# A change to a kernel

A Trainium2 kernel in raw Bass. Each change is traced through the code before it is run; then its result is given, and at the end why.

## The inputs

From the reference program:

~~~python
D_MODEL = 1024
BATCH = 1
SEQ = 512
DEPTH = 1
N_HEADS = 8
HEAD_DIM = 64
V_DIM = 2 * HEAD_DIM
QK_WIDTH = N_HEADS * 2 * HEAD_DIM
ATTN_WIDTH = N_HEADS * V_DIM
Q_BLOCK = 128
SSM_WIDTH = D_MODEL // 2
SSM_GROUP = 16
SSM_GROUPS = SSM_WIDTH // SSM_GROUP
SSM_STATE = 64
DT_MIN = 1e-3
DT_MAX = 1e-1
D_FF = 4 * D_MODEL
N_BUCKETS = 32
MAX_DISTANCE = 128
EPS = 1e-6
IN_WIDTH = 2 * QK_WIDTH + ATTN_WIDTH + SSM_WIDTH + 2 * D_MODEL
SPLITS = [QK_WIDTH, 2 * QK_WIDTH, 2 * QK_WIDTH + ATTN_WIDTH,
          2 * QK_WIDTH + ATTN_WIDTH + SSM_WIDTH,
          2 * QK_WIDTH + ATTN_WIDTH + SSM_WIDTH + D_MODEL]
kernel_name = 'hybrid_diffattn_s5_gated_block'
~~~

The reference program's inputs, by name, type and shape:

~~~text
x: float32 [1, 512, 1024]
g_mix: float32 [1, 1024]
w_in: float32 [1, 1024, 5632]
lambda_q1: float32 [1, 64]
lambda_k1: float32 [1, 64]
lambda_q2: float32 [1, 64]
lambda_k2: float32 [1, 64]
subln_g: float32 [1, 128]
rel_bias: float32 [32, 8]
ssm_a_re: float32 [1, 32, 64]
ssm_a_im: float32 [1, 32, 64]
ssm_log_dt: float32 [1, 32]
ssm_b_re: float32 [1, 32, 64, 16]
ssm_b_im: float32 [1, 32, 64, 16]
ssm_c_re: float32 [1, 32, 16, 64]
ssm_c_im: float32 [1, 32, 16, 64]
ssm_d: float32 [1, 512]
w_glu: float32 [1, 512, 2048]
w_out: float32 [1, 1024, 1024]
g_mlp: float32 [1, 1024]
w1: float32 [1, 1024, 4096]
w2: float32 [1, 4096, 1024]
g_final: float32 [1024]
~~~

## The kernel

This version passes the check below. Parts that the changes do not touch are left out, as marked.

~~~python
import math
from contextlib import ExitStack
import numpy as np
import concourse.bass as bass
from concourse import mybir
from concourse.alu_op_type import AluOpType as ALU
ACT = mybir.ActivationFunctionType
F32 = mybir.dt.float32
F32R = mybir.dt.float32r
P = 128
SEQ, D_MODEL = 512, 1024
N_HEADS, HEAD_DIM, V_DIM = 8, 64, 128
SSM_WIDTH, SSM_GROUP, SSM_GROUPS, SSM_STATE = 512, 16, 32, 64
D_FF = 4096
N_BUCKETS, MAX_DISTANCE = 32, 128
EPS = 1e-6
LAM_INIT = 0.8 - 0.6 * math.exp(-0.3 * 0)
MASKED = -1e30
TOK = SEQ // P
KT = D_MODEL // P
UT = SSM_WIDTH // P
PAIRS = SSM_GROUPS // 2
HALF = SEQ // 2
BIAS_W = 640
BLOCKS = N_HEADS * TOK
RING = 4
U_SSM, U_V, U_GA, U_QK, U_GS, U_GLU, U_OUT, U_MLP = 0, 4, 12, 20, 36, 44, 52, 60
N_UNITS = U_MLP + 64
COL_Q, COL_K, COL_V, COL_U, COL_GA, COL_GS = 0, 1024, 2048, 3072, 3584, 4608
B_SCORE, B_WT, B_O, B_QK, B_Y, B_BU, B_T = 0, 2, 3, 4, 5, 6, 4
# ... lines 31 to 38 left out
def build(nc, x, g_mix, w_in, lambda_q1, lambda_k1, lambda_q2, lambda_k2, subln_g, rel_bias,
# ... lines 40 to 43 left out
    at = {"next": base}
    def sb(name, shape, dt=F32, offset=None):
        size = 4 * int(np.prod(shape[1:]))
        if offset is None:
            offset = at["next"]
            at["next"] += (size + 31) // 32 * 32
        at[name] = offset
        return nc.alloc_sbuf_tensor_at(name, list(shape), dt, offset=offset)
    def sem(name):
        return ctx.enter_context(nc.semaphore(name))
    ident = sb("ident", [P, P])
    hT_hi = sb("hT_hi", [P, KT, SEQ], F32R)
    hT_lo = sb("hT_lo", [P, KT, SEQ], F32R)
# ... lines 57 to 59 left out
    mixA = sb("mixA", [P, TOK, D_MODEL])
    V = sb("V", [P, TOK, D_MODEL])
    uT = sb("uT", [P, UT, SEQ])
    E_re = sb("E_re", [P, PAIRS, HALF])
    BT = sb("BT", [P, 2, 2, UT, P])
    CT = sb("CT", [P, PAIRS, 2, 2, 32])
    E_im = sb("E_im", [P, PAIRS, HALF])
    rt = sb("rt", [P, 4, SEQ])
    st = sb("st", [P, 2, SEQ])
    qT = sb("qT", [P, 2, SEQ])
    kT = sb("kT", [P, 2, SEQ])
    bias = sb("bias", [P, 2, SEQ])
    Pm = sb("Pm", [P, 2, 2, SEQ])
    wT = sb("wT", [P, 2, SEQ])
    mag = sb("mag", [P, 5, PAIRS])
    coef = sb("coef", [P, 2, 2, PAIRS])
    pw = sb("pw", [P, 2, 2, PAIRS])
    pwt = sb("pwt", [P, 4, PAIRS])
    cols = sb("cols", [P, 2 * KT + UT])
# ... lines 79 to 86 stand in the diff
    rinv = sb("rinv", [P, 8, 2])
    cfac = sb("cfac", [P, 2, 1])
    nlam = sb("nlam", [P, 4])
    osq = sb("osq", [P, V_DIM])
    eps_t = sb("eps_t", [P, 1])
    halfpi = sb("halfpi", [P, 1])
    assert at["next"] <= nc.sbuf_usable_end, (at["next"], nc.sbuf_usable_end)
    pt = at["qT"]
    prm = sb("prm", [PAIRS, 20, P], offset=pt)
    b_nat = sb("b_nat", [P, 2, PAIRS, SSM_GROUP], offset=pt + 10240)
    c_nat = sb("c_nat", [P, 2, UT, 2, SSM_STATE], offset=pt + 12288)
    c_pk = sb("c_pk", [P, 2, PAIRS, SSM_GROUP], offset=pt + 16384)
    oneh = sb("oneh", [N_BUCKETS, BIAS_W], offset=pt + 18432)
    frow = sb("frow", [N_HEADS, BIAS_W], offset=pt + 20992)
    lamv = sb("lamv", [P, 2, 2, HEAD_DIM], offset=at["rt"] + 11264)
    cols_nat = sb("cols_nat", [2 * KT + UT, P], offset=pt + 23552)
    bb = sb("bb", [P, 2, PAIRS, 32], offset=at["rt"])
    bt = sb("bt", [P, 4, PAIRS, SSM_GROUP], offset=at["rt"] + 4096)
    rb = sb("rb", [N_BUCKETS, N_HEADS], offset=at["rt"] + 8192)
# ... lines 106 to 134 stand in the diff
    gates_done = sem("gates_done"); zt_used = sem("zt_used")
    cols_turned = sem("cols_turned"); cols_copied = sem("cols_copied")
    prep = sem("prep"); lam_dots = sem("lam_dots"); args_ready = sem("args_ready"); prm_ready = sem("prm_ready"); prm_copied = sem("prm_copied"); prep_act = sem("prep_act"); prm_turned = sem("prm_turned")
    table = sem("table"); bb_ready = sem("bb_ready"); bb_turned = sem("bb_turned")
    BT_ready = sem("BT_ready"); c_turned = sem("c_turned"); c_packed = sem("c_packed")
    bu_ready = sem("bu_ready"); bu_read = sem("bu_read"); ssm_step = sem("ssm_step")
    y_ready = sem("y_ready"); y_done = sem("y_done"); gelu_done = sem("gelu_done")
    gT_hi_done = sem("gT_hi_done"); gT_lo_done = sem("gT_lo_done")
    qk_copied = sem("qk_copied")
    score_ready = sem("score_ready"); score_read = sem("score_read"); nmax_ready = sem("nmax_ready")
    exp_done = sem("exp_done"); att_step = sem("att_step"); wT_ready = sem("wT_ready")
    wT_copied = sem("wT_copied"); pv_done = sem("pv_done"); o_squared = sem("o_squared")
    o_gated = sem("o_gated"); rsub_step = sem("rsub_step"); mixed_done = sem("mixed_done")
    f_relu = sem("f_relu"); f_hi_done = sem("f_hi_done")
    f_sq = sem("f_sq"); f_lo_done = sem("f_lo_done"); out_ready = sem("out_ready")
    NAT_OUT, NAT_END = 2 * TOK, 12 * TOK
# ... lines 151 to 155 left out
    def unit_source(u):
# ... lines 157 to 164 left out
        if u < U_GLU:
            return row_unit(w_in, 256 * ((u - U_GS) % 4), COL_GS + 512 * ((u - U_GS) // 4))
        if u < U_OUT:
            c = (u - U_GLU) // 2
            return row_unit(w_glu, 256 * ((u - U_GLU) % 2), (1 - c % 2) * D_MODEL + 512 * (c // 2))
        if u < U_MLP:
            return row_unit(w_out, 256 * ((u - U_OUT) % 4), 512 * ((u - U_OUT) // 4))
        kind, quarter = MLP_ORDER[(u - U_MLP) // 8]
        n = (u - U_MLP) % 8
        if kind == "up":
            return col_unit(w1, 1024 * quarter + P * n)
        return row_unit(w2, 1024 * quarter + 256 * (n % 4), 512 * (n // 4))
    MLP_ORDER = [("up", 0), ("up", 1), ("down", 0), ("up", 2), ("down", 1), ("up", 3), ("down", 2), ("down", 3)]
    def last_unit(c):
# ... lines 179 to 184 left out
        if c < 10:
            return U_GLU + 2 * (c - 6) + 1
        if c < 12:
            return U_OUT + 4 * (c - 10) + 3
        step = MLP_ORDER.index(("down", (c - 12) // 2))
        return U_MLP + 8 * step + 4 * ((c - 12) % 2) + 3
    def wait_rows(eng, c, t):
        if t < TOK - 1:
            eng.wait_ge(nat_ready, (TOK - 1) * c + t + 1)
        else:
            eng.wait_ge(unit_used, last_unit(c) + 1)
# ... lines 196 to 202 stand in the diff
            dst = raw[:, u % RING, :]
            src = unit_source(u)
            sp.dma_start(dst.rearrange("p (k n) -> p k n", k=src.shape[1]), src).then_inc(raw_in[u % RING], 16)
        def load_bias(h):
            if h >= 2:
                sp.wait_ge(score_read, 2 * TOK * (h - 1))
            else:
                sp.wait_ge(BT_ready, 4)
                sp.wait_ge(c_packed, 4)
                sp.wait_ge(table, 1)
                sp.wait_ge(frow_done, 16)
            src = bass.AP(frow_dram.tensor, h * P * BIAS_W + P - 1, [[BIAS_W - 1, P], [1, SEQ]])
            sp.dma_start(bias[:, h % 2, :], src).then_inc(bias_in[h % 2], 16)
        for u in range(N_UNITS):
# ... lines 217 to 219 left out
                load_bias(1)
            if U_QK + 6 <= u < U_QK + 6 + 2 * (N_HEADS - 2) and u % 2 == 0:
                load_bias((u - U_QK - 6) // 2 + 2)
            if u == U_OUT:
# ... lines 224 to 236 stand in the diff
        nc.gpsimd.memset(eps_t[:, :], EPS).then_inc(tiles_set, 1)
        nc.gpsimd.memset(halfpi[:, :], math.pi / 2).then_inc(tiles_set, 1)
        pool.wait_ge(ident_set, 1)
        nc.gpsimd.affine_select(out=ident[:, :], in_=ident[:, :], compare_op=ALU.not_equal, fill=1.0,
                                base=0, pattern=[[-1, P]], channel_multiplier=1).then_inc(ident_set, 1)
        nc.gpsimd.memset(bb[:, :, :, :], 0.0).then_inc(tiles_set, 1)
        nc.gpsimd.memset(CT[:, :, :, :, :], 0.0).then_inc(tiles_set, 1)
        nc.gpsimd.memset(E_re[:, :, 0:1], 1.0).then_inc(tiles_set, 1)
        nc.gpsimd.memset(E_im[:, :, 0:1], 0.0).then_inc(tiles_set, 1)
        for u in range(N_UNITS):
            pool.wait_ge(w_hi_done, u + 1)
            nc.gpsimd.tensor_tensor(w_lo[:, u % RING, :], raw[:, u % RING, :],
                                    w_hi[:, u % RING, :].bitcast(F32), ALU.subtract).then_inc(w_lo_done, 1)
    @block.scalar
# ... lines 251 to 263 stand in the diff
                         (bass.AP(lambda_k2.tensor, 0, [[0, P], [1, HEAD_DIM]]), lamv[:, 1, 1, :]),
                         (rel_bias, rb[:, :]), (onehot, oneh[:, :]),
                         (ssm_b_re[0].rearrange("(i two) s h -> (two s) i h", two=2), b_nat[:, 0, :, :]),
                         (ssm_b_im[0].rearrange("(i two) s h -> (two s) i h", two=2), b_nat[:, 1, :, :]),
# ... lines 268 to 271 left out
            act.dma_start(dst, src).then_inc(consts_in, 16)
        def split_hi(u):
            if u >= N_UNITS:
                return
            act.wait_ge(raw_in[u % RING], 16 * (u // RING + 1))
# ... lines 277 to 319 stand in the diff
            act.wait_ge(unit_used, U_SSM + u + 1)
            nc.scalar.activation(uT[:, u, :], ps[:, u, :], ACT.Identity).then_inc(u_copied, 1)
        def copy_c():
            for ri in range(2):
                act.wait_ge(c_turned, ri + 1)
                for g2 in range(2):
                    rows = slice(64 * g2, 64 * g2 + 64)
                    src = ps[rows, 4 + ri, :].rearrange("p (t j g h) -> p (t j) g h", t=UT, g=2, h=SSM_GROUP)
                    nc.scalar.activation(c_pk[rows, ri, :, :], src[:, :, g2, :], ACT.Identity).then_inc(c_packed, 1)
        def copy_bb(half):
            for n in (2 * half, 2 * half + 1):
                act.wait_ge(bb_turned, n + 1)
                nc.scalar.activation(BT[:, n // 2, n % 2, :, :].rearrange("p t s -> p (t s)"),
                                     ps[:, 6 + n % 2, :], ACT.Identity).then_inc(BT_ready, 1)
        for u in range(U_V, U_QK):
            split_hi(u + 2)
# ... lines 336 to 341 left out
            if last:
                for t in range(TOK):
                    wait_rows(act, c, t)
                    if c < 2:
                        nc.scalar.activation(V[:, t, 512 * c:512 * c + 512], ps[:, t, :],
                                             ACT.Identity).then_inc(nat_copied, 1)
                    else:
                        if c == 2:
                            act.wait_ge(table, 1)
                        nc.scalar.activation(mixA[:, t, 512 * (c - 2):512 * (c - 1)], ps[:, t, :], ACT.Tanh,
                                             scale=0.5).then_inc(nat_copied, 1)
        def copy_qk(v):
# ... lines 354 to 360 left out
            dst = (qT, kT)[v % 2][:, h % 2, :]
            nc.scalar.activation(dst, ps[:, B_QK, :], ACT.Identity,
                                 scale=(HEAD_DIM ** -0.5 if v % 2 == 0 else 1.0)).then_inc(qk_copied, 1)
        def exps(n):
            L = P * (n % TOK + 1)
            act.wait_ge(nmax_ready, n + 1)
            for m in range(2):
                nc.scalar.activation(Pm[:, n % 2, m, 0:L], Pm[:, n % 2, m, 0:L], ACT.Exp,
                                     bias=nmx[:, n % 2, m:m + 1],
                                     accum_out=sums[:, n % 2, m:m + 1]).then_inc(exp_done, 1)
        def copy_wT(n):
# ... lines 372 to 375 left out
            nc.scalar.activation(wT[:, n % 2, 0:L], ps[:, B_WT, 0:L], ACT.Identity).then_inc(wT_copied, 1)
        def square_o(h):
            act.wait_ge(pv_done, TOK * (h + 1))
            for i in range(TOK):
# ... lines 380 to 382 left out
                nc.scalar.activation(osq[:, :], ps[:, B_O, P * i:P * i + P], ACT.Square,
                                     scale=rinv[:, n % 8, 0:1],
                                     accum_out=ssq[:, i, h:h + 1]).then_inc(o_squared, 1)
        for v in range(2):
            split_hi(U_QK + v + 2)
            copy_qk(v)
        for n in range(BLOCKS + 2):
            h, i = n // TOK, n % TOK
            if n < BLOCKS:
                exps(n)
                if i % 2 == 0 and h < N_HEADS - 1:
                    split_hi(U_QK + 2 * (h + 1) + i // 2 + 2)
            if 1 <= n <= BLOCKS:
                copy_wT(n - 1)
            if i % 2 == 1 and h < N_HEADS - 1:
# ... lines 398 to 400 left out
        for u in range(U_GS, U_GLU):
            split_hi(u + 2)
            c = 4 + (u - U_GS) // 4
            if (u - U_GS) % 4 == 3:
                for t in range(TOK):
                    wait_rows(act, c, t)
                    nc.scalar.activation(mixS[:, t, 512 * (c - 4):512 * (c - 3)], ps[:, t, :], ACT.Tanh,
                                         scale=0.5).then_inc(nat_copied, 1)
        act.wait_ge(o_squared, BLOCKS)
        nc.scalar.activation(ssq[:, :, :], ssq[:, :, :], ACT.Sqrt, bias=eps_t[:, :],
                             scale=1.0 / V_DIM).then_inc(rsub_step, 1)
        for k in range(UT):
            act.wait_ge(y_done, k + 1)
            nc.scalar.activation(uT[:, k, :], uT[:, k, :], ACT.Gelu_apprx_tanh).then_inc(gelu_done, 1)
        for k in range(UT):
            act.wait_ge(gelu_done, k + 1)
            nc.scalar.activation(gT_hi[:, k, :], uT[:, k, :], ACT.Identity).then_inc(gT_hi_done, 1)
# ... lines 418 to 423 stand in the diff
                    wait_rows(act, c, t)
# ... lines 425 to 442 stand in the diff
                u = U_MLP + 8 * step + n
                split_hi(u + 2)
                if kind == "up":
                    act.wait_ge(unit_used, u + 1)
# ... lines 447 to 449 left out
                    nc.scalar.activation(fr[:, f % 2, :], ps[:, B_T + f % 4, :], ACT.Relu).then_inc(f_relu, 1)
                    act.wait_ge(f_relu, f + 1)
                    if quarter >= 2 and n == 0:
                        act.wait_ge(unit_used, U_MLP + 8 * (MLP_ORDER.index(("down", quarter - 2)) + 1))
# ... lines 454 to 465 stand in the diff
        def link(ins):
            steps[0] += 1
            ins.then_inc(prep, 1)
        def settle():
            dve.wait_ge(prep, steps[0])
        TT, TS, STT = nc.vector.tensor_tensor, nc.vector.tensor_scalar, nc.vector.scalar_tensor_tensor
        def turn_lo(g, k, gain):
            dve.wait_ge(hT_hi_done, KT * g + k + 1)
            src, hi = ps[:, B_T + k % 4, :], hT_hi[:, k, :].bitcast(F32)
            if gain is None:
                ins = TT(hT_lo[:, k, :], src, hi, ALU.subtract)
            else:
# ... lines 478 to 507 stand in the diff
        link(TS(nlam[:, 0:1], nlam[:, 0:1], -LAM_INIT, None, ALU.add))
        def prow(i):
            return prm[:, i, :]
        A_RE, A_IM, A_DT, TH, MAG, COS, SIN, TURNS, RED, ABS, LR, LI, DEN, T0, T1, CR, CI = range(17)
        dt_b = dtt[:, 1, :].unsqueeze(2).to_broadcast([PAIRS, 2, SSM_STATE])
# ... lines 513 to 516 left out
        settle()
# ... lines 518 to 521 left out
        link(TS(prow(TURNS), prow(TH), 1.0 / (2 * math.pi), BIG, ALU.mult, ALU.add))
        settle()
        link(TS(prow(TURNS), prow(TURNS), -BIG, None, ALU.add))
        settle()
        link(STT(out=prow(RED), in0=prow(TURNS), scalar=-C1, in1=prow(TH), op0=ALU.mult, op1=ALU.add))
        settle()
        link(STT(out=prow(RED), in0=prow(TURNS), scalar=-C2, in1=prow(RED), op0=ALU.mult, op1=ALU.add))
        settle()
        link(STT(out=prow(RED), in0=prow(TURNS), scalar=-C3, in1=prow(RED), op0=ALU.mult, op1=ALU.add))
        settle()
        TS(prow(RED), prow(RED), 3.1415925, -3.1415925, ALU.min, ALU.max).then_inc(args_ready, 1)
        dve.wait_ge(args_ready, 2)
        STT(out=prow(ABS), in0=prow(RED), scalar=-1.0, in1=prow(RED), op0=ALU.mult,
# ... lines 535 to 537 left out
        settle()
        link(TT(prow(DEN), prow(T0), prow(T1), ALU.add))
        settle()
        link(nc.vector.reciprocal(prow(DEN), prow(DEN)))
        dve.wait_ge(prep_act, 5)
# ... lines 543 to 560 left out
        nc.vector.sem_inc(prm_ready, 1)
        dve.wait_ge(prm_turned, 1)
        nc.vector.tensor_copy(mag[:, :, :].rearrange("p a i -> p (a i)"), ps[:, 7, 0:5 * PAIRS]).then_inc(prm_copied, 1)
        dve.wait_ge(prm_copied, 1)
        def coef_b(half):
# ... lines 566 to 569 left out
            else:
                dve.wait_ge(tiles_set, 3)
# ... lines 572 to 576 left out
            for ri in range(2):
                for g2 in range(2):
                    rows, cols = slice(64 * g2, 64 * g2 + 64), slice(16 * g2, 16 * g2 + 16)
                    TT(bb[rows, ri, :, cols], bt[rows, 2 * ri, :, :], bt[rows, 2 * ri + 1, :, :],
                       (ALU.subtract, ALU.add)[ri]).then_inc(bb_ready, 1)
# ... lines 582 to 585 left out
        dve.wait_ge(tiles_set, 6)
        dve.wait_ge(turned, KT)
# ... lines 588 to 630 left out
        for g2 in range(2):
            rows, cols = slice(64 * g2, 64 * g2 + 64), slice(16 * g2, 16 * g2 + 16)
# ... lines 633 to 638 left out
        nc.vector.sem_inc(table, 1)
# ... lines 640 to 642 left out
        def ssm_part(i, part):
# ... lines 644 to 657 left out
            elif part == 1:
                done(2)
                TT(t[0], t[0], t[1], ALU.add).then_inc(ssm_step, 1)
# ... lines 661 to 663 left out
                for k in range(2):
                    done(5 + k)
                    nc.vector.tensor_tensor_scan(rt[:, 2 * k + 1, :], decay, rt[:, 2 * k, :], 0.0,
                                                 ALU.mult, ALU.add).then_inc(ssm_step, 1)
# ... lines 668 to 676 left out
            else:
# ... lines 678 to 680 left out
                TT(s[1], s[1], t[3], ALU.add).then_inc(ssm_step, 1)
        def y_skip(ut):
            dve.wait_ge(y_ready, 4 * ut + 4)
            STT(out=uT[:, ut, :], in0=uT[:, ut, :], scalar=d_col[:, ut:ut + 1], in1=ps[:, B_Y, :],
                op0=ALU.mult, op1=ALU.add).then_inc(y_done, 1)
# ... lines 686 to 690 left out
        def gate_a(c):
            for t in range(TOK):
                dve.wait_ge(nat_copied, TOK * (2 + c) + t + 1)
                g = mixA[:, t, 512 * c:512 * c + 512].rearrange("p (h v) -> p h v", v=V_DIM)
                STT(out=g, in0=g, scalar=1.0, in1=gsub[:, :].unsqueeze(1).to_broadcast([P, 4, V_DIM]),
                    op0=ALU.add, op1=ALU.mult).then_inc(gates_done, 1)
# ... lines 697 to 700 left out
        def pre(n):
# ... lines 702 to 707 left out
            for m in range(2):
                nc.vector.tensor_tensor_reduce(
                    out=Pm[:, n % 2, m, 0:L], in0=ps[:, B_SCORE + m, 0:L],
                    in1=bias[:, h % 2, SEQ - L:SEQ], scale=1.0, scalar=-3e38,
                    op0=ALU.add, op1=ALU.max, accum_out=mx[:, n % 2, m:m + 1]).then_inc(score_read, 1)
            dve.wait_ge(score_read, 2 * n + 2)
            TS(nmx[:, n % 2, :], mx[:, n % 2, :], -1.0, None, ALU.mult).then_inc(nmax_ready, 1)
        def post(n):
            L = P * (n % TOK + 1)
            dve.wait_ge(exp_done, 2 * n + 2)
            nc.vector.reciprocal(rinv[:, n % 8, :], sums[:, n % 2, :]).then_inc(att_step, 1)
# ... lines 719 to 722 left out
            STT(out=Pm[:, n % 2, 0, 0:L], in0=Pm[:, n % 2, 1, 0:L], scalar=cfac[:, n % 2, :],
                in1=Pm[:, n % 2, 0, 0:L], op0=ALU.mult, op1=ALU.add).then_inc(att_step, 1)
        def gate_o(h):
            dve.wait_ge(o_squared, TOK * (h + 1))
            for i in range(TOK):
                n = TOK * h + i
                g = mixA[:, i, V_DIM * h:V_DIM * h + V_DIM]
                STT(out=g, in0=ps[:, B_O, P * i:P * i + P], scalar=rinv[:, n % 8, 0:1], in1=g,
                    op0=ALU.mult, op1=ALU.mult).then_inc(o_gated, 1)
        dve.wait_ge(gates_done, 2 * TOK)
        for n in range(BLOCKS + 2):
            h, i = n // TOK, n % TOK
            if n < BLOCKS:
# ... lines 736 to 742 left out
        def gate_s(c):
            for t in range(TOK):
                dve.wait_ge(nat_copied, TOK * (4 + c) + t + 1)
                g = mixS[:, t, 512 * c:512 * c + 512]
                TS(g, g, 0.25, 0.25, ALU.mult, ALU.add).then_inc(gates_done, 1)
# ... lines 748 to 752 left out
        for k in range(UT):
            dve.wait_ge(gT_hi_done, k + 1)
            TT(gT_lo[:, k, :], uT[:, k, :], gT_hi[:, k, :].bitcast(F32), ALU.subtract).then_inc(gT_lo_done, 1)
        for half in range(2):
            cols = slice(512 * half, 512 * half + 512)
            for t in range(TOK):
                n = TOK * half + t
                dve.wait_ge(nat_copied, TOK * (6 + half) + t + 1)
# ... lines 761 to 767 stand in the diff
                wait_rows(dve, (7 + 2 * half), t)
                dve.wait_ge(zt_used, TOK * half + t + 1)
                TT(mixS[:, t, cols], ps[:, t, :], mixS[:, t, cols], ALU.mult).then_inc(nat_added, 1)
            dve.wait_ge(rsub_step, 2)
            dve.wait_ge(o_gated, BLOCKS)
            for t in range(TOK):
                dve.wait_ge(nat_added, TOK * half + t + 1)
                for h in range(4 * half, 4 * half + 4):
# ... lines 776 to 782 stand in the diff
            for t in range(TOK):
                wait_rows(dve, c, t)
# ... lines 785 to 795 stand in the diff
            if kind == "up":
                for n in range(8):
                    dve.wait_ge(f_relu, f + 1)
                    if f >= 2:
                        dve.wait_ge(f_lo_done, f - 1)
                    TT(fs[:, f % 2, :], fr[:, f % 2, :], fr[:, f % 2, :], ALU.mult).then_inc(f_sq, 1)
                    dve.wait_ge(f_sq, f + 1)
                    dve.wait_ge(f_hi_done, f + 1)
# ... lines 804 to 817 stand in the diff
    def _(pe):
        def mm3(dst, a_hi, a_lo, b_hi, b_lo, start, stop):
# ... lines 820 to 827 stand in the diff
            return mm
        def row_unit_mm(u, c, r, n_rows, hi, lo, ready, per_row):
            pe.wait_ge(w_lo_done, u + 1)
            for t in range(TOK):
                if r == 0:
                    nat_free(c, t)
                for k2 in range(2):
                    k = 2 * r + k2
                    if t == 0 and ready is not None:
                        pe.wait_ge(ready, per_row + k + 1)
                    wc = slice(512 * k2, 512 * k2 + 512)
                    tc_ = slice(P * t, P * t + P)
                    mm = mm3(ps[:, t, :], hi[:, k, tc_], lo[:, k, tc_], w_hi[:, u % RING, wc],
# ... lines 841 to 849 left out
        def nat_free(c, t):
            if c == 0:
                pe.wait_ge(u_copied, UT)
            elif c == 4:
                pe.wait_ge(score_read, 2 * BLOCKS)
                pe.wait_ge(wT_copied, BLOCKS)
                pe.wait_ge(o_gated, BLOCKS)
            elif c - 1 in COPIED:
# ... lines 858 to 873 stand in the diff
                mm.then_inc(turned, 1)
        def drive(i):
            j, ut = i % 4, i // 4
# ... lines 877 to 881 left out
            for c in range(2):
                for ri in range(2):
                    mm = nc.tensor.matmul(ps[:, B_BU + ri, HALF * c:HALF * c + HALF], BT[rows, c, ri, ut, :],
                                          uT[rows, ut, HALF * c:HALF * c + HALF], start=True, stop=True)
            mm.then_inc(bu_ready, 1)
        def readout(i):
# ... lines 888 to 893 left out
            for c in range(2):
                for ri in range(2):
                    mm = nc.tensor.matmul(ps[32 * j:32 * j + 32, B_Y, HALF * c:HALF * c + HALF],
                                          CT[:, i, c, ri, :], st[:, ri, HALF * c:HALF * c + HALF],
# ... lines 898 to 918 stand in the diff
                                     ident[0:PAIRS, 0:PAIRS])
        mm.then_inc(prm_turned, 1)
# ... lines 921 to 927 stand in the diff
                mm.then_inc(c_turned, 1)
        def turn_bb(half):
            for ri in range(2):
                pe.wait_ge(bb_ready, 4 * half + 2 * ri + 2)
                if half:
# ... lines 933 to 935 left out
                for ut in range(UT):
                    mm = nc.tensor.transpose(ps[:, 6 + ri, P * ut:P * ut + P],
# ... lines 938 to 970 left out
        def scores(n):
# ... lines 972 to 974 left out
            if n == 0:
                pe.wait_ge(nat_copied, 4 * TOK)
            else:
                pe.wait_ge(score_read, 2 * n)
# ... lines 979 to 983 left out
        def turn_w(n):
# ... lines 985 to 987 left out
            for j in range(n % TOK + 1):
                mm = nc.tensor.transpose(ps[:, B_WT, P * j:P * j + P], Pm[:, n % 2, 0, P * j:P * j + P],
                                         ident[:, :])
            mm.then_inc(wT_ready, 1)
        def pv(n):
# ... lines 993 to 996 left out
            for j in range(i + 1):
                mm = nc.tensor.matmul(ps[:, B_O, P * i:P * i + P], wT[:, n % 2, P * j:P * j + P],
                                      V[:, j, V_DIM * h:V_DIM * h + V_DIM], start=(j == 0), stop=(j == i))
            mm.then_inc(pv_done, 1)
        for n in range(BLOCKS + 2):
# ... lines 1002 to 1004 left out
            if n < BLOCKS:
                scores(n)
                if h < N_HEADS - 1:
# ... lines 1008 to 1012 left out
            if 1 <= n <= BLOCKS:
                turn_w(n - 1)
        for u in range(U_GS, U_GLU):
# ... lines 1016 to 1020 left out
                readout(12 + n // 2)
            elif n < 6:
                drive(13 + n // 2)
# ... lines 1024 to 1034 stand in the diff
                u = U_MLP + 8 * step + n
# ... lines 1036 to 1042 stand in the diff
                    unit_done(mm)
                    f += 1
                else:
                    row_unit_mm(u, 12 + 2 * quarter + n // 4, n % 4, 4, fT_hi[:, quarter % 2, :, :],
                                fT_lo[:, quarter % 2, :, :], f_lo_done, 8 * quarter)
    ctx.close()
_INS = ['x', 'g_mix', 'w_in', 'lambda_q1', 'lambda_k1', 'lambda_q2', 'lambda_k2', 'subln_g', 'rel_bias',
        'ssm_a_re', 'ssm_a_im', 'ssm_log_dt', 'ssm_b_re', 'ssm_b_im', 'ssm_c_re', 'ssm_c_im', 'ssm_d',
        'w_glu', 'w_out', 'g_mlp', 'w1', 'w2', 'g_final']
def kernel(**inputs):
# ... lines 1053 to 1062 left out
    out = nc.dram_tensor("out", (1, SEQ, D_MODEL), F32, kind="ExternalOutput").ap()
# ... lines 1064 to 1066 left out
~~~

## The check

Each version is built for the chip and then run in the instruction-level simulator with its race detector on. The run must end, and the outputs must be finite and agree with the reference within bounds. A version can fail by a data race, a semaphore race, a deadlock, NaN or inf, wrong values, a read of memory that it has not written, or a refusal by the build. The simulator fills memory that was never written with NaN and refuses most reads of bytes that still belong to an earlier tile.

## Change 1, to the kernel above

~~~diff
--- before.py
+++ after.py
@@ -79,8 +79,9 @@
     gsub = sb("gsub", [P, V_DIM])
     ssq = sb("ssq", [P, TOK, N_HEADS])
     rsub = sb("rsub", [P, TOK, N_HEADS])
-    ms = sb("ms", [P, 3, TOK])
+    ms = sb("ms", [P, 3, 2, TOK])
     rstd = sb("rstd", [P, 3, TOK])
+    rstd2 = sb("rstd2", [P, TOK])
     mx = sb("mx", [P, 2, 2])
     nmx = sb("nmx", [P, 2, 2])
     sums = sb("sums", [P, 2, 2])
@@ -106,29 +107,28 @@
     dtt = sb("dtt", [PAIRS, 2, 2], offset=at["rt"] + 8256)
     em = sb("em", [P, 2, PAIRS, HALF // 2], offset=at["mixA"])
     mixS = sb("mixS", [P, TOK, D_MODEL], offset=at["V"])
-    gT_hi = sb("gT_hi", [P, UT, SEQ], F32R, offset=at["E_re"])
-    gT_lo = sb("gT_lo", [P, UT, SEQ], F32R, offset=at["E_re"] + 8192)
-    zt = sb("zt", [P, 2, SEQ], offset=at["qT"])
-    junk = sb("junk", [P, D_MODEL], offset=at["Pm"])
+    gT_hi = sb("gT_hi", [P, UT, SEQ], F32R, offset=at["qT"])
+    gT_lo = sb("gT_lo", [P, UT, SEQ], F32R, offset=at["bias"])
+    zt = sb("zt", [P, 2, SEQ], offset=at["Pm"] + 4096)
+    junk = sb("junk", [P, D_MODEL], offset=at["wT"])
     x2 = sb("x2", [P, TOK, D_MODEL], offset=at["E_im"])
-    xn2 = sb("xn2", [P, TOK, D_MODEL], offset=at["mixA"])
     fT_hi = sb("fT_hi", [P, 2, KT, SEQ], F32R, offset=at["mixA"])
     fT_lo = sb("fT_lo", [P, 2, KT, SEQ], F32R, offset=at["mixA"] + 32768)
     fr = sb("fr", [P, 2, SEQ], offset=at["rt"])
     fs = sb("fs", [P, 2, SEQ], offset=at["rt"] + 4096)
-    gfin = sb("gfin", [P, D_MODEL], offset=at["kT"])
+    gfin = sb("gfin", [P, D_MODEL], offset=at["st"])
     assert at["fT_lo"] + 32768 <= at["E_im"]
     ps = ctx.enter_context(nc.psum_tensor("ps", [P, 8, 512], F32))
     g1_col, g2_col, d_col = cols[:, 0:KT], cols[:, KT:2 * KT], cols[:, 2 * KT:2 * KT + UT]
     frow_dram = nc.dram_tensor("frow_dram", [N_HEADS, P, BIAS_W], F32, kind="Internal").ap()
-    x_in = sem("x_in"); x_again = sem("x_again"); out_stored = sem("out_stored")
+    x_in = [sem(f"x_in{t}") for t in range(TOK)]; cols_in = sem("cols_in"); x_again = sem("x_again"); out_stored = sem("out_stored")
     consts_in = sem("consts_in"); prm_in = sem("prm_in"); gfin_in = sem("gfin_in")
     frow_out = sem("frow_out"); frow_done = sem("frow_done"); frow_mm = sem("frow_mm")
     bias_in = [sem(f"bias_in{i}") for i in range(2)]
     raw_in = [sem(f"raw_in{i}") for i in range(RING)]
     w_hi_done = sem("w_hi_done"); w_lo_done = sem("w_lo_done"); unit_used = sem("unit_used")
     ident_set = sem("ident_set"); tiles_set = sem("tiles_set")
-    x_sq = sem("x_sq"); x_rt = sem("x_rt"); x_rstd = sem("x_rstd"); x_scaled = sem("x_scaled")
+    x_sq = sem("x_sq"); ms_sum = sem("ms_sum"); scale_ready = sem("scale_ready"); x_rt = sem("x_rt"); x_rstd = sem("x_rstd"); x_scaled = sem("x_scaled")
     turned = sem("turned"); hT_hi_done = sem("hT_hi_done"); hT_lo_done = sem("hT_lo_done")
     u_copied = sem("u_copied")
     nat_ready = sem("nat_ready"); nat_copied = sem("nat_copied"); nat_added = sem("nat_added")
@@ -196,7 +196,7 @@
     @block.sync
     def _(sp):
         for t in range(TOK):
-            sp.dma_start(mixA[:, t, :], x[0, P * t:P * t + P, :]).then_inc(x_in, 16)
+            sp.dma_start(mixA[:, t, :], x[0, P * t:P * t + P, :]).then_inc(x_in[t], 16)
         def load_raw(u):
             if u >= RING:
                 sp.wait_ge(w_lo_done, u - RING + 1)
@@ -224,13 +224,12 @@
                 sp.wait_ge(y_done, UT)
                 for t in range(TOK):
                     sp.dma_start(x2[:, t, :], x[0, P * t:P * t + P, :]).then_inc(x_again, 16)
-                sp.wait_ge(score_read, 2 * BLOCKS)
                 sp.dma_start(gfin[:, :], bass.AP(g_final.tensor, 0, [[0, P], [1, D_MODEL]])).then_inc(gfin_in, 16)
         for t in range(TOK):
             sp.wait_ge(out_ready, t + 1)
             sp.dma_start(out[0, P * t:P * t + P, :], x2[:, t, :]).then_inc(out_stored, 16)
         sp.wait_ge(out_stored, 16 * TOK)
-    N_PRM, N_CONST = 3, 16
+    N_PRM, N_CONST, N_COLS = 3, 13, 3
     @block.gpsimd
     def _(pool):
         nc.gpsimd.memset(ident[:, :], 0.0).then_inc(ident_set, 1)
@@ -251,13 +250,25 @@
     def _(act):
         def col(src):
             return src.rearrange("(k p) -> k p", p=P)
+        for src, dst in ((col(g_mix[0]), cols_nat[0:KT, :]), (col(g_mlp[0]), cols_nat[KT:2 * KT, :]),
+                         (col(ssm_d[0]), cols_nat[2 * KT:, :])):
+            act.dma_start(dst, src).then_inc(cols_in, 16)
         for src, dst in ((ssm_log_dt[0].rearrange("(i two) -> i two", two=2), dtt[:, 0, :]),
                          (ssm_a_re[0].rearrange("(i two) s -> i (two s)", two=2), prm[:, 0, :]),
                          (ssm_a_im[0].rearrange("(i two) s -> i (two s)", two=2), prm[:, 1, :])):
             act.dma_start(dst, src).then_inc(prm_in, 16)
-        for src, dst in ((col(g_mix[0]), cols_nat[0:KT, :]), (col(g_mlp[0]), cols_nat[KT:2 * KT, :]),
-                         (col(ssm_d[0]), cols_nat[2 * KT:, :]),
-                         (bass.AP(subln_g.tensor, 0, [[0, P], [1, V_DIM]]), gsub[:, :]),
+        act.wait_ge(tiles_set, 2)
+        nc.scalar.activation(osq[:, 0:1], eps_t[:, :], ACT.Sqrt)
+        for t in range(TOK):
+            act.wait_ge(x_in[t], 16)
+            if t:
+                act.wait_ge(x_sq, t)
+            nc.scalar.activation(V[:, 0, :], mixA[:, t, :], ACT.Square,
+                                 accum_out=ms[:, 0, 0, t:t + 1]).then_inc(x_sq, 1)
+            act.wait_ge(x_sq, t + 1)
+            nc.scalar.activation(ms[:, 0, 1, t:t + 1], ms[:, 0, 0, t:t + 1], ACT.Sqrt, bias=eps_t[:, :],
+                                 scale=1.0 / D_MODEL).then_inc(x_rt, 1)
+        for src, dst in ((bass.AP(subln_g.tensor, 0, [[0, P], [1, V_DIM]]), gsub[:, :]),
                          (bass.AP(lambda_q1.tensor, 0, [[0, P], [1, HEAD_DIM]]), lamv[:, 0, 0, :]),
                          (bass.AP(lambda_k1.tensor, 0, [[0, P], [1, HEAD_DIM]]), lamv[:, 0, 1, :]),
                          (bass.AP(lambda_q2.tensor, 0, [[0, P], [1, HEAD_DIM]]), lamv[:, 1, 0, :]),
@@ -277,43 +288,30 @@
             if u >= RING:
                 act.wait_ge(unit_used, u - RING + 1)
             nc.scalar.activation(w_hi[:, u % RING, :], raw[:, u % RING, :], ACT.Identity).then_inc(w_hi_done, 1)
-        def row_stats(g, t, src):
-            nc.scalar.activation(junk[:, :], src, ACT.Square, accum_out=ms[:, g, t:t + 1]).then_inc(x_sq, 1)
-        def row_root(g):
-            act.wait_ge(x_sq, TOK * (g + 1))
-            act.wait_ge(tiles_set, 2)
-            nc.scalar.activation(ms[:, g, :], ms[:, g, :], ACT.Sqrt, bias=eps_t[:, :],
-                                 scale=1.0 / D_MODEL).then_inc(x_rt, 1)
         def turn_hi(g, k, gain):
             act.wait_ge(turned, KT * g + k + 1)
             kw = {} if gain is None else {"scale": gain[:, k:k + 1]}
             nc.scalar.activation(hT_hi[:, k, :], ps[:, B_T + k % 4, :], ACT.Identity, **kw).then_inc(hT_hi_done, 1)
-        for t in range(TOK):
-            if t == 0:
-                act.wait_ge(x_in, 16 * TOK)
-            else:
-                act.wait_ge(x_sq, t)
-            nc.scalar.activation(V[:, 0, :], mixA[:, t, :], ACT.Square,
-                                 accum_out=ms[:, 0, t:t + 1]).then_inc(x_sq, 1)
-        row_root(0)
-        split_hi(0)
-        split_hi(1)
-        act.wait_ge(prm_in, 16 * N_PRM)
-        nc.scalar.activation(dtt[:, 1, :], dtt[:, 0, :], ACT.Exp).then_inc(prep_act, 1)
-        act.wait_ge(lam_dots, 2)
-        nc.scalar.activation(nlam[:, 2:4], nlam[:, 0:2], ACT.Exp).then_inc(prep_act, 1)
         act.wait_ge(cols_turned, 1)
         nc.scalar.activation(cols[:, :], ps[:, 0, 0:2 * KT + UT], ACT.Identity).then_inc(cols_copied, 1)
         act.wait_ge(cols_copied, 1)
         for k in range(KT):
             turn_hi(0, k, g1_col)
+            if k == 1:
+                split_hi(0)
+            if k == 3:
+                split_hi(1)
+        act.wait_ge(prm_in, 16 * N_PRM)
+        nc.scalar.activation(dtt[:, 1, :], dtt[:, 0, :], ACT.Exp).then_inc(prep_act, 1)
+        act.wait_ge(lam_dots, 2)
+        nc.scalar.activation(nlam[:, 2:4], nlam[:, 0:2], ACT.Exp).then_inc(prep_act, 1)
         act.wait_ge(args_ready, 1)
         nc.scalar.activation(prm[:, 4, :], prm[:, 2, :], ACT.Exp).then_inc(prep_act, 1)
         act.wait_ge(args_ready, 3)
         nc.scalar.activation(prm[:, 6, :], prm[:, 8, :], ACT.Sin).then_inc(prep_act, 1)
         nc.scalar.activation(prm[:, 5, :], prm[:, 9, :], ACT.Sin, bias=halfpi[0:PAIRS, :],
                              scale=-1.0).then_inc(prep_act, 1)
-        act.wait_ge(frow_out, 1)
+        act.wait_ge(frow_out, 2)
         act.dma_start(frow_dram, frow[:, :].unsqueeze(1).to_broadcast([N_HEADS, P, BIAS_W])).then_inc(frow_done, 16)
         for u in range(U_SSM, U_V):
             split_hi(u + 2)
@@ -418,6 +416,9 @@
         for u in range(U_GLU, U_OUT):
             split_hi(u + 2)
             c = 6 + (u - U_GLU) // 2
+            if u == U_GLU + 6:
+                for k in range(0, 4):
+                    turn_hi(1, k, None)
             if (u - U_GLU) % 4 == 1:
                 for t in range(TOK):
                     n = TOK * ((c - 6) // 2) + t
@@ -425,18 +426,22 @@
                     if n >= 2:
                         act.wait_ge(zt_used, n - 1)
                     nc.scalar.activation(zt[:, n % 2, :], ps[:, t, :], ACT.Tanh, scale=0.5).then_inc(nat_copied, 1)
-        for k in range(KT):
-            turn_hi(1, k, None)
         for u in range(U_OUT, U_MLP):
             split_hi(u + 2)
-        for t in range(TOK):
-            act.wait_ge(nat_added, NAT_OUT + TOK + t + 1)
-            if t:
-                act.wait_ge(x_sq, TOK + t)
-            row_stats(1, t, x2[:, t, :])
-        row_root(1)
-        for k in range(KT):
+            if u == U_OUT + 1:
+                for k in range(4, 8):
+                    turn_hi(1, k, None)
+            if u == U_OUT + 6:
+                for k in range(0, 4):
+                    turn_hi(2, k, g2_col)
+        for k in range(4, 8):
             turn_hi(2, k, g2_col)
+        def half_stats(g, half, t, count, before):
+            act.wait_ge(nat_added, count)
+            if before:
+                act.wait_ge(x_sq, before)
+            nc.scalar.activation(junk[:, 0:512], x2[:, t, 512 * half:512 * half + 512], ACT.Square,
+                                 accum_out=ms[:, g, half, t:t + 1]).then_inc(x_sq, 1)
         f = 0
         for step, (kind, quarter) in enumerate(MLP_ORDER):
             for n in range(8):
@@ -454,12 +459,27 @@
                     nc.scalar.activation(fT_hi[:, quarter % 2, n, :], fr[:, f % 2, :],
                                          ACT.Square).then_inc(f_hi_done, 1)
                     f += 1
+                    if quarter == 0 and n >= 4:
+                        t = n - 4
+                        for half in range(2):
+                            half_stats(1, half, t, 4 * TOK, TOK + 2 * t + half)
+                        if t == 3:
+                            act.wait_ge(x_sq, 3 * TOK)
+                            act.wait_ge(ms_sum, 1)
+                            nc.scalar.activation(ms[:, 1, 1, :], ms[:, 1, 1, :], ACT.Identity, bias=eps_t[:, :],
+                                                 scale=1.0 / D_MODEL).then_inc(x_rt, 1)
         for t in range(TOK):
-            act.wait_ge(nat_added, NAT_END - TOK + t + 1)
-            if t:
-                act.wait_ge(x_sq, 2 * TOK + t)
-            row_stats(2, t, x2[:, t, :])
-        row_root(2)
+            half_stats(2, 0, t, NAT_END - TOK, 3 * TOK + t)
+        act.wait_ge(x_sq, 4 * TOK)
+        nc.scalar.activation(ms[:, 2, 0, :], ms[:, 2, 0, :], ACT.Identity, bias=eps_t[:, :],
+                             scale=1.0 / D_MODEL).then_inc(x_rt, 1)
+        nc.scalar.activation(osq[:, 0:1], eps_t[:, :], ACT.Sqrt)
+        for t in range(TOK):
+            half_stats(2, 1, t, NAT_END - TOK + t + 1, 4 * TOK + t)
+            act.wait_ge(x_sq, 4 * TOK + t + 1)
+            act.wait_ge(x_rt, TOK + 2)
+            nc.scalar.activation(ms[:, 2, 1, t:t + 1], ms[:, 2, 1, t:t + 1], ACT.Sqrt,
+                                 bias=ms[:, 2, 0, t:t + 1], scale=1.0 / D_MODEL).then_inc(x_rt, 1)
     @block.vector
     def _(dve):
         steps = [0]
@@ -478,30 +498,25 @@
                 ins = STT(out=hT_lo[:, k, :], in0=src, scalar=gain[:, k:k + 1], in1=hi,
                           op0=ALU.mult, op1=ALU.subtract)
             ins.then_inc(hT_lo_done, 1)
-        def scale_rows(g, src, dst):
-            dve.wait_ge(x_rt, g + 1)
-            nc.vector.reciprocal(rstd[:, g, :], ms[:, g, :]).then_inc(x_rstd, 1)
-            dve.wait_ge(x_rstd, g + 1)
-            for t in range(TOK):
-                TS(dst[:, t, :], src[:, t, :], rstd[:, g, t:t + 1], None, ALU.mult).then_inc(x_scaled, 1)
+        for t in range(TOK):
+            dve.wait_ge(x_rt, t + 1)
+            nc.vector.reciprocal(rstd[:, 0, t:t + 1], ms[:, 0, 1, t:t + 1]).then_inc(x_rstd, 1)
+            dve.wait_ge(x_rstd, t + 1)
+            TS(mixA[:, t, :], mixA[:, t, :], rstd[:, 0, t:t + 1], None, ALU.mult).then_inc(x_scaled, 1)
+        dve.wait_ge(cols_copied, 1)
+        for k in range(KT):
+            turn_lo(0, k, g1_col)
         dve.wait_ge(consts_in, 16 * N_CONST)
         for j in range(2):
-            TT(lamv[:, j, 0, :], lamv[:, j, 0, :], lamv[:, j, 1, :], ALU.mult).then_inc(prep, 1)
-        steps[0] = 2
+            link(TT(lamv[:, j, 0, :], lamv[:, j, 0, :], lamv[:, j, 1, :], ALU.mult))
         settle()
         for j in range(2):
             nc.vector.tensor_reduce(nlam[:, j:j + 1], lamv[:, j, 0, :], mybir.AxisListType.X,
                                     ALU.add).then_inc(lam_dots, 1)
         link(TS(gsub[:, :], gsub[:, :], (1.0 - LAM_INIT) * 0.5, None, ALU.mult))
-        scale_rows(0, mixA, mixA)
-        dve.wait_ge(cols_copied, 1)
-        for k in range(KT):
-            turn_lo(0, k, g1_col)
         dve.wait_ge(frow_mm, 1)
-        link(TS(frow[:, 0:512], ps[0:N_HEADS, 4, :], 1.0, None, ALU.mult))
-        link(TS(frow[:, 512:BIAS_W], ps[0:N_HEADS, 5, 0:BIAS_W - 512], 0.0, MASKED, ALU.mult, ALU.add))
-        settle()
-        nc.vector.sem_inc(frow_out, 1)
+        TS(frow[:, 0:512], ps[0:N_HEADS, 4, :], 1.0, None, ALU.mult).then_inc(frow_out, 1)
+        TS(frow[:, 512:BIAS_W], ps[0:N_HEADS, 5, 0:BIAS_W - 512], 0.0, MASKED, ALU.mult, ALU.add).then_inc(frow_out, 1)
         dve.wait_ge(prep_act, 2)
         link(TT(nlam[:, 0:1], nlam[:, 3:4], nlam[:, 2:3], ALU.subtract))
         settle()
@@ -761,7 +776,10 @@
                 dve.wait_ge(gates_done, 4 * TOK)
                 STT(out=mixS[:, t, cols], in0=zt[:, n % 2, :], scalar=1.0, in1=mixS[:, t, cols],
                     op0=ALU.add, op1=ALU.mult).then_inc(zt_used, 1)
-            if half == 0:
+            if half:
+                for k in range(0, 4):
+                    turn_lo(1, k, None)
+            else:
                 dve.wait_ge(rsub_step, 1)
                 nc.vector.reciprocal(rsub[:, :, :], ssq[:, :, :]).then_inc(rsub_step, 1)
             for t in range(TOK):
@@ -776,7 +794,7 @@
                     hc = slice(V_DIM * h, V_DIM * h + V_DIM)
                     STT(out=mixA[:, t, hc], in0=mixA[:, t, hc], scalar=rsub[:, t, h:h + 1], in1=mixS[:, t, hc],
                         op0=ALU.mult, op1=ALU.add).then_inc(mixed_done, 1)
-        for k in range(KT):
+        for k in range(4, 8):
             turn_lo(1, k, None)
         dve.wait_ge(x_again, 16 * TOK)
         def add_chunk(c, index):
@@ -785,11 +803,17 @@
                 if index > 3:
                     dve.wait_ge(nat_added, TOK * (index - 2) + t + 1)
                 cols = slice(512 * (c % 2), 512 * (c % 2) + 512)
-                TT(x2[:, t, cols], x2[:, t, cols], ps[:, t, :], ALU.add).then_inc(nat_added, 1)
+                if c < 12:
+                    ins = TT(x2[:, t, cols], x2[:, t, cols], ps[:, t, :], ALU.add)
+                else:
+                    ins = STT(out=x2[:, t, cols], in0=ps[:, t, :], scalar=rstd2[:, t:t + 1], in1=x2[:, t, cols],
+                              op0=ALU.mult, op1=ALU.add)
+                ins.then_inc(nat_added, 1)
         add_chunk(10, 2)
+        for k in range(0, 4):
+            turn_lo(2, k, g2_col)
         add_chunk(11, 3)
-        scale_rows(1, x2, xn2)
-        for k in range(KT):
+        for k in range(4, 8):
             turn_lo(2, k, g2_col)
         f = 0
         for kind, quarter in MLP_ORDER:
@@ -804,14 +828,20 @@
                     TT(fT_lo[:, quarter % 2, n, :], fs[:, f % 2, :], fT_hi[:, quarter % 2, n, :].bitcast(F32),
                        ALU.subtract).then_inc(f_lo_done, 1)
                     f += 1
+                if quarter == 0:
+                    dve.wait_ge(x_sq, 3 * TOK)
+                    TT(ms[:, 1, 1, :], ms[:, 1, 0, :], ms[:, 1, 1, :], ALU.add).then_inc(ms_sum, 1)
+                    dve.wait_ge(x_rt, TOK + 1)
+                    nc.vector.reciprocal(rstd2[:, :], ms[:, 1, 1, :]).then_inc(scale_ready, 1)
+                    dve.wait_ge(scale_ready, 1)
             else:
                 for half in range(2):
                     add_chunk(12 + 2 * quarter + half, 4 + 2 * quarter + half)
-        dve.wait_ge(x_rt, 3)
-        nc.vector.reciprocal(rstd[:, 2, :], ms[:, 2, :]).then_inc(x_rstd, 1)
-        dve.wait_ge(x_rstd, 3)
         dve.wait_ge(gfin_in, 16)
         for t in range(TOK):
+            dve.wait_ge(x_rt, TOK + 2 + t + 1)
+            nc.vector.reciprocal(rstd[:, 2, t:t + 1], ms[:, 2, 1, t:t + 1]).then_inc(x_rstd, 1)
+            dve.wait_ge(x_rstd, TOK + t + 1)
             STT(out=x2[:, t, :], in0=x2[:, t, :], scalar=rstd[:, 2, t:t + 1], in1=gfin[:, :],
                 op0=ALU.mult, op1=ALU.mult).then_inc(out_ready, 1)
     @block.tensor
@@ -820,8 +850,13 @@
             nc.tensor.matmul(dst, a_hi, b_hi, start=start, stop=False)
             nc.tensor.matmul(dst, a_hi, b_lo, start=False, stop=False)
             return nc.tensor.matmul(dst, a_lo, b_hi, start=False, stop=stop)
+        mlp_first = U_MLP
         def col_mm(u, bank, ks):
             for k in ks:
+                if u == U_SSM:
+                    pe.wait_ge(hT_lo_done, k + 1)
+                elif u == mlp_first:
+                    pe.wait_ge(hT_lo_done, 2 * KT + k + 1)
                 c = slice(P * k, P * k + P)
                 mm = mm3(ps[:, bank, :], w_hi[:, u % RING, c], w_lo[:, u % RING, c],
                          hT_hi[:, k, :], hT_lo[:, k, :], k == 0, k == KT - 1)
@@ -858,16 +893,17 @@
                 pe.wait_ge(nat_copied, TOK * COPIED[c - 1] + t + 1)
             else:
                 pe.wait_ge(nat_added, TOK * ADDED[c - 1] + t + 1)
-        def turn(g, src, ready, count):
-            for k in range(KT):
+        def turn(g, ks, src, ready, count):
+            pe.wait_ge(ready, count)
+            for k in ks:
                 if k >= 4:
                     pe.wait_ge(hT_lo_done, KT * g + k - 3)
                 elif g == 1:
                     pe.wait_ge(qk_copied, 2 * N_HEADS)
+                    pe.wait_ge(nat_copied, 5 * TOK)
                     pe.wait_ge(y_done, UT)
                 elif g == 2:
                     pe.wait_ge(hT_lo_done, 2 * KT)
-                pe.wait_ge(ready, count(k))
                 for t in range(TOK):
                     mm = nc.tensor.transpose(ps[:, B_T + k % 4, P * t:P * t + P], src[:, t, P * k:P * k + P],
                                              ident[:, :])
@@ -898,21 +934,21 @@
                                           start=(ri == 0), stop=(ri == 1), tile_position=(0, 32 * j))
             mm.then_inc(y_ready, 1)
         pe.wait_ge(ident_set, 2)
-        pe.wait_ge(consts_in, 16 * N_CONST)
+        pe.wait_ge(cols_in, 16 * N_COLS)
         nc.tensor.transpose(ps[:, 0, 0:2 * KT + UT], cols_nat[:, :],
                             ident[0:2 * KT + UT, 0:2 * KT + UT]).then_inc(cols_turned, 1)
-        turn(0, mixA, x_scaled, lambda k: TOK)
-        pe.wait_ge(consts_in, 16 * N_CONST)
-        pe.wait_ge(hT_lo_done, 6)
-        nc.tensor.matmul(ps[0:N_HEADS, 4, :], rb[:, :], oneh[:, 0:512], start=True, stop=True)
-        nc.tensor.matmul(ps[0:N_HEADS, 5, 0:BIAS_W - 512], rb[:, :], oneh[:, 512:BIAS_W], start=True,
-                         stop=True).then_inc(frow_mm, 1)
+        turn(0, range(KT), mixA, x_scaled, TOK)
         for u in range(U_SSM, U_V):
             pe.wait_ge(w_lo_done, u + 1)
             if u == 0:
-                pe.wait_ge(hT_lo_done, KT)
+                pe.wait_ge(cols_copied, 1)
             mm = col_mm(u, u, range(KT))
             unit_done(mm)
+            if u == 1:
+                pe.wait_ge(consts_in, 16 * N_CONST)
+                nc.tensor.matmul(ps[0:N_HEADS, 4, :], rb[:, :], oneh[:, 0:512], start=True, stop=True)
+                nc.tensor.matmul(ps[0:N_HEADS, 5, 0:BIAS_W - 512], rb[:, :], oneh[:, 512:BIAS_W], start=True,
+                                 stop=True).then_inc(frow_mm, 1)
         pe.wait_ge(prm_ready, 1)
         for n, row in enumerate((4, 5, 6, 15, 16)):
             mm = nc.tensor.transpose(ps[:, 7, PAIRS * n:PAIRS * n + PAIRS], prm[:, row, :],
@@ -921,7 +957,7 @@
         def turn_c():
             for ri in range(2):
                 if ri == 0:
-                    pe.wait_ge(frow_out, 1)
+                    pe.wait_ge(frow_out, 2)
                 for ut in range(UT):
                     mm = nc.tensor.transpose(ps[:, 4 + ri, P * ut:P * ut + P],
                                              c_nat[:, ri, ut, :, :].rearrange("p a s -> p (a s)"), ident[:, :])
@@ -1024,11 +1060,16 @@
         for u in range(U_GLU, U_OUT):
             n = u - U_GLU
             row_unit_mm(u, 6 + n // 2, n % 2, 2, gT_hi, gT_lo, gT_lo_done, 0)
-        turn(1, mixA, mixed_done, lambda k: 16 * (k // 4) + 16)
+            if n == 5:
+                turn(1, range(0, 4), mixA, mixed_done, 16)
         for u in range(U_OUT, U_MLP):
             n = u - U_OUT
+            if n == 1:
+                turn(1, range(4, 8), mixA, mixed_done, 32)
             row_unit_mm(u, 10 + n // 4, n % 4, 4, hT_hi, hT_lo, hT_lo_done, KT)
-        turn(2, xn2, x_scaled, lambda k: 2 * TOK)
+            if n == 6:
+                turn(2, range(0, 4), x2, nat_added, 3 * TOK)
+        turn(2, range(4, 8), x2, nat_added, 4 * TOK)
         f = 0
         for step, (kind, quarter) in enumerate(MLP_ORDER):
             for n in range(8):
@@ -1036,7 +1077,7 @@
                 if kind == "up":
                     pe.wait_ge(w_lo_done, u + 1)
                     if f < 4:
-                        pe.wait_ge(hT_lo_done, 3 * KT)
+                        pe.wait_ge(hT_lo_done, 2 * KT + 4 + f + 1)
                     else:
                         pe.wait_ge(f_relu, f - 3)
                     mm = col_mm(u, B_T + f % 4, range(KT))
~~~

### Trace

1. Hunks in order.
- Buffers: `ms` becomes [P,3,2,TOK]; `rstd2` is new.
- Overlays: `gT_hi` to qT/kT, `gT_lo` to bias and half of Pm, `zt` to Pm+4096, `junk` to wT, `gfin` to st; `xn2` is gone.
- Semaphores: `x_in` per tile; `cols_in`, `ms_sum`, `scale_ready` new.
- Sync: per-tile x_in; gfin loses a score_read wait. N_CONST is 13, N_COLS 3.
- Scalar: cols DMAs first, x statistics tile by tile, remaining constants after, split_hi between turns, turn_hi(1) and (2) in halves, half-row statistics.
- Vector: per-tile scaling, frow_out counted to 2, turn_lo in halves, `rstd2` folded into down chunks, per-tile final.
- Tensor: `turn` takes ks; frow matmuls after u=1; finer hT_lo_done waits.

2. Overlay sizes. From qT the layout is qT 4096, kT 4096, bias 4096, Pm 8192, wT 4096 bytes. `gT_hi` (8192) fills qT and kT. `gT_lo` (8192) fills bias and Pm[:,0]. `zt` (4096) fills Pm[:,1]. `junk` (4096) fills wT. `gfin` (4096) fills st. None of them overlaps another. The growth is tens of bytes.

3. Are old readers finished? qT/kT are read by PE scores. ACT `exps(31)` waits nmax_ready 32, which follows score_read 64, and gT_hi is written later on ACT. Pm is read by turn_w; ACT `copy_wT` follows wT_ready, DVE's gT_lo follows gT_hi_done, and zt is written by ACT itself. Bias is read by DVE, which waits score_read 64 before it writes gT_lo. wT is read by pv; `square_o` waits pv_done on ACT before junk is used. That chain holds for every moved buffer but st.

4. `gfin` without score_read: st is read by readout. SP still executes `sp.wait_ge(y_done, UT)`; y_done 4 needs y_ready 16, all pairs. The removed wait protected kT, no longer the target. lamv, rb and dtt in st were consumed far earlier.

5. Start. ACT waits tiles_set 2 before using eps_t. For t=0: x_in[0], Square, x_sq 1, Sqrt, x_rt 1. DVE waits x_rt 1, writes rstd, waits x_rstd 1, scales mixA[:,0]. For t=3: x_sq 4, x_rt 4. The Square has read mixA[:,t] before DVE overwrites it, since ACT waits x_sq t+1 before the root. PE waits x_scaled 4.

6. Can the start deadlock? cols_in 48 comes from ACT's first DMAs, so PE turns cols and ACT copies them. ACT runs turn_hi(0,k), with split_hi(0) after k=1 waiting only on raw_in. DVE turn_lo needs cols_copied and hT_hi_done. ACT's 13 constant DMAs are issued before turn_hi, so lam_dots arrives. The list lost 3 of 16 entries, giving 13.

7. frow: previously hT_lo_done 6 guarded banks 4 and 5. Now col_mm for u=0 waits hT_lo_done up to 8 before the matmuls after u=1, so it is stronger. Bank 0 is guarded by cols_copied. DVE gives two frow_out; ACT and turn_c wait 2. The prep count: two links make 2, settle waits 2, gsub makes 3; the frow links go away together with their settle.

8. Turn(1, 0..3) after GLU n=5. It needs mixed_done 16: half 0 gives 4 tiles × 4 heads, mixA columns 0 to 511, exactly k 0..3. Does DVE reach it? It needs c=7 rows (unit 3) and ACT's zt for c=6 at U_GLU+1. Both precede. Banks 4 to 7 are protected by qk_copied 16 and y_done 4; B_BU was read before the last readouts.
ACT turns at U_GLU+6, after zt for c=8 at U_GLU+5, which needs unit_used U_GLU+6, counted on PE before the turn. DVE's turn_lo in half 1 sits after the zt STTs, so it blocks nobody. hT's last readers, the U_GS units, are earlier on PE, whose matmuls complete in program order according to the Trainium skill's tensor engine page.

9. Turn(1, 4..7) at U_OUT n=1: mixed_done 32 needs c=9, complete. Each k waits hT_lo_done 9..12, given by half 1. Unit n=0 uses k 0,1 and waits 9,10. ACT reaches its half at U_OUT+1 after split_hi(U_OUT+3), whose unit_used wait is U_OUT. It advances.

10. Turn(2, 0..3) after U_OUT n=6: does it overwrite hT still in use? Chunk 11 is n=4..7 with k=2r,2r+1; n=6 uses 4,5 and n=7 uses 6,7. So hT 0..3 is finished after n=5. Ready is nat_added 12: 8 from GLU plus chunk 10, columns 0..511. It also waits hT_lo_done 16 for the banks.
DVE runs add_chunk(10), turn_lo(2,0..3), add_chunk(11). ACT's turn_hi at U_OUT+6 comes after split_hi(U_OUT+8); n=7's weights were split at U_OUT+5, so PE can finish n=7. Turn(2, 4..7) waits nat_added 16. The order is satisfiable.

11. MLP first units: f=0 waits hT_lo_done 21 and, inside col_mm, 17 to 24. f=3 waits 24. Bank 4+f was last held by k=4+f, read by turn_lo number 16+4+f+1. That matches.

12. Is deferring the norm right? hT now holds x2·g2. relu(r·a)² equals r²·relu(a)² for r>0, and r² is 1/(mean+eps). `ms[:,1,1]` becomes the sum times 1/D_MODEL plus eps, and `rstd2` is its reciprocal. Chunks 12 and up compute ps·rstd2 + x2. The algebra is kept.

13. Statistics counts. x_sq stands at 4; half_stats(1) waits 4,5,…,11 and ends at 12. DVE waits 12, adds, ms_sum 1; ACT waits it, gives x_rt 5; DVE waits TOK+1=5, then scale_ready. Cycle? DVE's n=7 needs only f_relu 8 and f_hi_done 8, issued before ACT's statistics. x2 is not written by chunk 12 until after this, so the reads are ordered.

14. End. NAT_END is 48. half_stats(2,0,t) waits 44: chunk 18, columns 0..511, final. x_sq goes to 16, x_rt to 6. Meanwhile DVE writes columns 512 and up, disjoint. half 1 waits 45+t; Sqrt takes bias ms[:,2,0,t], which includes eps and was waited for by x_rt 6. DVE waits 7+t and x_rstd 5+t. Each in-place x2 write follows both squares.

15. fT over the old areas: fT_hi quarter 0 lands on mixA, last read by turn(1), which ACT has passed through `turned`; quarter 1 lands on mixS, last read before mixed_done. fT_lo lands on uT and E_re; the last uT reads are under gT_hi_done or, on DVE, under gT_lo_done, which PE waits for before the GLU rows that DVE then waits for. gT no longer lies there, so nothing new is at risk.

16. The dummy `activation(osq[:, 0:1], …Sqrt)` writes have no increment. osq is scratch touched by ACT alone, a strict FIFO queue, with waits on later ACT increments before the next osq write. No reader exists.

17. No fault was found. The riskiest new access is turn_hi(2,0..3) overwriting hT while chunk 11 is unfinished; the `if n == 6:` placement of turn(2) after the k 0..3 units closes it. The remaining doubt is in left-out lines. The forecast is a pass.

Verdict before the run: it passes the check (chance of passing: 88 in 100).

### Result

The version passed the check.

## Why change 1 passed

A near version deadlocked:

~~~text
DeadlockException: Deadlock detected!
simulate(): machine quiescent with 46 timeline(s) still parked — deadlock:
  core 0 I-1303: parked on SemWait { wait: SyncWait { sync_type: semaphore, id: 138, ant_name: Some("zt_used"), wait_mode: sem_ge_imm, wait_value: Some(5), wait_reg: None }, receive_overhead_ns: 8 }
  core 0 I-257: parked on SemWait { wait: SyncWait { sync_type: semaphore, id: 120, ant_name: Some("w_lo_done"), wait_mode: sem_ge_imm, wait_value: Some(53), wait_reg: None }, receive_overhead_ns: 0 }
[cut]
~~~

From that version to this one:

~~~diff
--- before.py
+++ after.py
@@ -777,5 +777,8 @@
                 STT(out=mixS[:, t, cols], in0=zt[:, n % 2, :], scalar=1.0, in1=mixS[:, t, cols],
                     op0=ALU.add, op1=ALU.mult).then_inc(zt_used, 1)
-            if half == 0:
+            if half:
+                for k in range(0, 4):
+                    turn_lo(1, k, None)
+            else:
                 dve.wait_ge(rsub_step, 1)
                 nc.vector.reciprocal(rsub[:, :, :], ssq[:, :, :]).then_inc(rsub_step, 1)
@@ -792,7 +795,4 @@
                     STT(out=mixA[:, t, hc], in0=mixA[:, t, hc], scalar=rsub[:, t, h:h + 1], in1=mixS[:, t, hc],
                         op0=ALU.mult, op1=ALU.add).then_inc(mixed_done, 1)
-            if half == 0:
-                for k in range(0, 4):
-                    turn_lo(1, k, None)
         for k in range(4, 8):
             turn_lo(1, k, None)
~~~

The place most likely to break is the handshake between `zt` and the first half of turn 1. ACT runs `turn_hi(1, k, None)` for k 0..3 at `u == U_GLU + 6`, after the `zt` tanhs for c=8 at `U_GLU + 5`. Those are n=4..7, and each first executes `act.wait_ge(zt_used, n - 1)`, so n=6 needs `zt_used` 5.

In the near version DVE ran `turn_lo(1, k, None)` at the end of half 0, with `zt_used` at 4. Its k=0 call waits `hT_hi_done` 9, which ACT produces only after n=6. The fifth `zt_used` increment is half 1's first STT, behind that call. So ACT and DVE wait on each other. The message's I-1303, waiting `zt_used` 5, fits ACT at n=6. The `w_lo_done` 53 wait follows: with ACT stuck at unit 49, splits end at unit 51, so the count stays at 52. Which queue I-257 sits on is not named; likely `load_raw` for unit 56.

Here `if half:` puts the calls after half 1's four STTs. They wait only `nat_copied` and `gates_done`, so `zt_used` reaches 8 first. The rule comes from the code: an in-order queue must not wait on something that needs its own later increment.

The trace in hindsight. Step 8 decided it: "DVE's turn_lo in half 1 sits after the zt STTs, so it blocks nobody". That is the line the near version lacked, though the trace never computed the `zt_used` 5 wait, and step 17 named a different risk as the greatest.

Step 13 is false: "DVE's n=7 needs only f_relu 8 and f_hi_done 8, issued before ACT's statistics". The statistics start at n=4, so six of the eight squares are issued before the n=7 pair; DVE also waits `f_lo_done` 6 and `f_sq` 8. No cycle follows, because those squares wait `nat_added` 16, already met. Step 15 omits BT, which `fT_lo` also covers.

Step 8's bank argument and step 4's pair count lean on left-out lines. The pass settles those doubts in the simulator; the chip was not run.

To carry over. When a consumer's work is moved earlier in an in-order queue beside a two-slot buffer such as `zt`, check whether the producer of what it waits for must first get a slot released by a later instruction of that same queue.
